# Two-layer network of gated mixer, memory cross-attention and product-key experts

A Trainium2 kernel in raw Bass, and a series of changes to it. Each change is traced through the code, then its result is given.

SP streams each layer's 340 weight slabs through the four slots of `raw`, and the next load of a slot waits for `lo_ready`. For each slab the Scalar engine writes a rounded copy `w_hi`, the Vector engine writes the remainder `w_lo`, and the Tensor engine sums three products of weight and operand parts in PSUM. Most projections leave PSUM through the Scalar engine (`act_evac`) or as Vector additions into the residual `xT` (`dve_evac`), while GpSimd multiplies some early projections by the inverse root mean square `rstd_pre`. All engines but SP run the same loop over `DEPTH` = 2 layers, and counting semaphores such as `raw_loaded`, `hi_ready`, `lo_ready` and `slab_done` order them. After the loop a final norm writes `xn`, which SP stores in two halves.

## The inputs

The reference program's inputs, by name, type and shape:

~~~text
x: float32 [1, 256, 1024]
mem: float32 [1, 256, 1024]
g_mix: float32 [2, 1024]
w_in: float32 [2, 1024, 3592]
b_if: float32 [2, 8]
conv_w: float32 [2, 3, 512]
conv_b: float32 [2, 512]
g_head: float32 [2, 512]
w_out: float32 [2, 1024, 1024]
g_xattn: float32 [2, 1024]
g_mem: float32 [2, 1024]
w_xq: float32 [2, 1024, 1024]
w_xk: float32 [2, 1024, 1024]
w_xv: float32 [2, 1024, 1024]
w_xo: float32 [2, 1024, 1024]
g_ffn: float32 [2, 1024]
w_pq: float32 [2, 1024, 2048]
sub_keys: float32 [2, 8, 2, 128, 128]
u_experts: float32 [2, 16384, 1024]
v_experts: float32 [2, 16384, 1024]
g_final: float32 [1024]
~~~

## The kernel

This version passes the check below. Parts that the changes do not touch are left out, as marked.

~~~python
from contextlib import ExitStack
import concourse.bass as bass
from concourse import mybir
FP32 = mybir.dt.float32
F32R = mybir.dt.float32r
U32 = mybir.dt.uint32
ALU = mybir.AluOpType
ACT = mybir.ActivationFunctionType
AX = mybir.AxisListType
ds = bass.ds
P = 128
D = 1024
KB = D // P
T = 256
TB = T // P
NMEM = 256
DEPTH = 2
EPS = 1e-6
LH = 4
LSTM_SCALE = 128 ** -0.5
XH = 4
X_SCALE = 256 ** -0.5
PH = 8
SETS = 2 * PH
TOPK = 16
NKEYS = 128
LOWEST = -3.4028234663852886e38
IN_SLABS, K_SLABS, OUT_SLABS, Q_SLABS, XV_SLABS, XO_SLABS, PQ_SLABS = 28, 8, 8, 8, 8, 8, 16
U_SLABS = V_SLABS = 128
IN_AT = 0
K1_AT = IN_AT + IN_SLABS
OUT_AT = K1_AT + K_SLABS // 2
K2_AT = OUT_AT + OUT_SLABS
Q_AT = K2_AT + K_SLABS // 2
XV_AT = Q_AT + Q_SLABS
XO_AT = XV_AT + XV_SLABS
PQ_AT = XO_AT + XO_SLABS
U_AT = PQ_AT + PQ_SLABS
V_AT = U_AT + U_SLABS
SLABS = V_AT + V_SLABS
Z_Q, Z_K, Z_V, Z_O, Z_B, Z_U, Z_C = range(0, IN_SLABS, 4)
Z_ORDER = (12, 16, 20, 24, 0, 8, 4)
RING = 4
IN_EV, K_EV = 0, IN_SLABS
Q_EV = K_EV + K_SLABS
PQ_EV = Q_EV + Q_SLABS
U_EV = PQ_EV + PQ_SLABS
ACT_EVS = U_EV + U_SLABS
DVE_EVS = OUT_SLABS + XO_SLABS
G_MIX, G_MEM, G_XATTN, G_FFN = 0, 8, 16, 24
G_HEAD, CONV_W, CONV_B, B_IF, W_IF = 32, 36, 48, 52, 60
N_PARAM = W_IF + KB * 8
USE_MIX, USE_MEM, USE_Y, USE_XATTN, USE_AO, USE_FFN, USES = range(7)
XN_INDEX = {USE_MIX: 0, USE_MEM: 1, USE_Y: 2, USE_XATTN: 3, USE_FFN: 4}
XN_USES = len(XN_INDEX)
PRE_MIX, PRE_FFN = 0, 1
X_PARTS = 4
CHUNKED = 2 * KB
NORM_MIX, NORM_MEM, NORM_XATTN, NORM_FFN, NORMS = range(5)
WHOLE = 2
KEYS_READ = 64
RETRIEVED = 88
ACT_SLOTS, POOL_SLOTS = (0, 2), (1, 3)
GROUPS = T // 4
class Steps:
    def __init__(self, eng, sem):
        self.eng, self.sem, self.n = eng, sem, 0
    def mark(self, ins):
        ins.then_inc(self.sem, 1)
        self.n += 1
    def join(self):
        self.eng.wait_ge(self.sem, self.n)
    def link(self, ins):
        self.mark(ins)
        self.join()
    def restart(self):
        self.join()
        self.eng.sem_clear(self.sem)
        self.n = 0
def trunk(nc, x, mem, slabs, params, sub_keys, out):
    ctx = ExitStack()
    with ctx:
        base = (nc.sbuf_base + 63) // 64 * 64
        limit = nc.sbuf_usable_end
        ctx.enter_context(nc.sbuf_tensor("arena", [P, (limit - base - 64) // 4], FP32))
        top = [base]
        def at(name, offset, shape, dt=FP32):
            return nc.alloc_sbuf_tensor_at(name, shape, dt, offset=offset)
        def sb(name, shape, dt=FP32):
            size = 4
            for n in shape[1:]:
                size *= n
            t = at(name, top[0], shape, dt)
            top[0] += (size + 31) // 32 * 32
            assert top[0] <= limit, name
            return t
# ... lines 97 to 121 left out
        def tmp(name, kib, shape, dt=FP32):
            size = 4
            for n in shape[1:]:
                size *= n
            assert kib * 1024 + size <= NKEYS * T * 4, name
            return at(name, gated_at + int(kib * 1024), shape, dt)
# ... lines 128 to 186 left out
        ps = ctx.enter_context(nc.psum_tensor("ps", [P, 8, 512], FP32))
        def pair(b0, n):
            return ps[:, b0:b0 + n // 2, :].rearrange("p b (i t) -> p (b i) t", i=2)
        def sem(name):
            return ctx.enter_context(nc.semaphore(name))
# ... lines 192 to 220 left out
        def settle(eng):
            eng.sem_inc(settled, 1)
        block = ctx.enter_context(nc.Block())
        @block.sync
        def _(sp):
            def load(j, slab):
                sp.dma_start(raw[:, j, :], slab).then_inc(raw_loaded[j], 16)
            sp.dma_start(xT[:], x).then_inc(x_loaded, 16)
            for j in range(RING):
                load(j, slabs[j])
            with sp.Fori(1, DEPTH * SLABS // RING) as g:
                for j in range(RING):
                    sp.wait_ge(lo_ready, g * RING + (j - RING + 1))
                    load(j, slabs[ds(g * RING + j, 1)].rearrange("o p f -> (o p) f"))
            for j in range(RING):
                sp.wait_ge(lo_ready, DEPTH * SLABS - RING + j + 1)
                load(j, slabs[j])
            for half in range(2):
                sp.wait_ge(out_ready, half + 1)
                sp.dma_start(out[:, 4 * half:4 * half + 4, :], xn[:, 4 * half:4 * half + 4, :]).then_inc(out_stored, 16)
            sp.wait_ge(out_stored, 32)
        @block.gpsimd
        def _(pool):
            nc.gpsimd.memset(ident[:], 0.0).then_inc(const_step, 1)
            nc.gpsimd.memset(ones[:], 1.0).then_inc(const_step, 1)
            nc.gpsimd.memset(eps[:], EPS).then_inc(consts, 1)
            pool.wait_ge(const_step, 2)
            nc.gpsimd.affine_select(out=ident[:], in_=ident[:], compare_op=ALU.not_equal, fill=1.0,
                                    base=0, pattern=[[-1, P]], channel_multiplier=1).then_inc(consts, 1)
            nc.gpsimd.affine_select(out=tri[:], in_=ones[:], compare_op=ALU.is_ge, fill=0.0,
                                    base=0, pattern=[[1, P]], channel_multiplier=-1).then_inc(consts, 1)
            nc.gpsimd.iota(iota[:], [[1, P]], base=0, channel_multiplier=0,
                           allow_small_or_imprecise_dtypes=True).then_inc(consts, 1)
            pool.dma_start(par[:], params[0]).then_inc(par_loaded, 16)
            def scale(dst, count, evacs, xns):
                pool.wait_ge(xn_ready, xns)
                pool.wait_ge(act_evac, evacs)
                for i in range(count):
                    last = nc.gpsimd.tensor_tensor(dst[:, i, :], dst[:, i, :], rstd_pre[:], ALU.mult)
                last.then_inc(scaled, 1)
            with pool.Fori(0, DEPTH) as layer:
                pool.wait_ge(x_ffn, layer * X_PARTS + X_PARTS)
                settle(pool)
                pool.dma_start(memT[:], mem).then_inc(mem_loaded, 16)
                scale(zT, 2 * RING, layer * ACT_EVS + 2 * RING + RING, layer * (2 * XN_USES) + 2 * XN_INDEX[USE_MIX] + 1)
                pool.wait_ge(slab_done, layer * SLABS + XO_AT)
                pool.dma_start(skT[:], sub_keys[ds(layer, 1)].rearrange("o p s k -> (o p) s k")).then_inc(keys_loaded, 16)
                scale(qpT, 2 * RING, layer * ACT_EVS + PQ_EV + 2 * RING + RING, layer * (2 * XN_USES) + 2 * XN_INDEX[USE_FFN] + 1)
                pool.wait_ge(act_ready, (layer + 1) * (2 * USES))
                settle(pool)
                pool.dma_start(par[:], params[ds(layer + 1, 1)].rearrange("o p f -> (o p) f")).then_inc(par_loaded, 16)
                pool.wait_ge(cols_ready, layer + 1)
                pool.wait_ge(slab_done, layer * SLABS + V_AT)
                settle(pool)
                with pool.Fori(0, GROUPS // RING) as g:
                    nc.gpsimd.tensor_copy(cols16[:], colT[:, ds(g * (4 * RING), 4 * RING)]).then_inc(pool_step, 1)
                    pool.wait_ge(pool_step, layer * (GROUPS // RING) + g + 1)
                    for s in POOL_SLOTS:
                        pool.wait_ge(gate_mm, layer * GROUPS + g * RING + s + 1)
                        settle(pool)
                        for i in range(4):
                            last = nc.gpsimd.tensor_scalar(hot_col[:, s, i, :], iota[:],
                                                           cols16[:, 4 * s + i:4 * s + i + 1], None, ALU.is_equal)
                        last.then_inc(hot_col_ready, 1)
                    pool.wait_ge(hot_col_ready, layer * (GROUPS // 2) + g * 2 + 2)
        @block.scalar
        def _(act):
            step = Steps(act, act_step)
            def turn(layer, at0, g, j, evac):
                act.wait_ge(slab_done, layer * SLABS + at0 + g * RING + j + 1)
                if evac is not None:
                    evac(j, g * RING + j).then_inc(act_evac, 1)
                act.wait_ge(raw_loaded[j], (layer * (SLABS // RING) + (at0 // RING + 2) + g) * 16)
                nc.scalar.activation(w_hi[:, j].rearrange("p k c -> p (k c)"), raw[:, j, :],
                                     ACT.Copy).then_inc(hi_ready, 1)
            def group(layer, at0, evac=None, slots=range(RING)):
                for j in slots:
                    turn(layer, at0, 0, j, evac)
            def section(layer, at0, slabs_n, evac=None):
                with act.Fori(0, slabs_n // RING) as g:
                    for j in range(RING):
                        turn(layer, at0, g, j, evac)
            def copy_to(dst, first=0):
                return lambda j, n: nc.scalar.activation(dst[:, ds(n + first, 1), :], ps[:, j:j + 1, 0:T], ACT.Copy)
            def squares(src):
                nc.scalar.activation(sq[:], src[:], ACT.Square, scale=D ** -0.5).then_inc(sq_ready, 1)
            def roots(count, dst=rstd, bank=7):
                act.wait_ge(ms_ready, count)
                nc.scalar.activation(dst[:], ps[:, bank, 0:T], ACT.Sqrt, bias=eps[:]).then_inc(root_ready, 1)
            def pre_part(k, g_col):
                nc.scalar.activation(pre_hi[:, k, :], xT[:, k, :], ACT.Copy,
                                     scale=par[:, g_col + k:g_col + k + 1]).then_inc(pre_hi_ready, 1)
            def x_group(layer, at0, ev, pre=None):
                for n in range(KB):
                    if n < KB - 1:
                        turn(layer, at0 + n // RING * RING, 0, n % RING, None)
                    act.wait_ge(dve_evac, layer * DVE_EVS + ev + RING + n + 1)
                    if pre is not None:
                        pre_part(n, pre)
                    nc.scalar.activation(sq[:, n, :], xT[:, n, :], ACT.Square, scale=D ** -0.5).then_inc(sq_chunk, 1)
                turn(layer, at0 + RING, 0, RING - 1, None)
            def operand_hi(layer, use, free_at=None, dst=act_hi, order=(0, 1)):
                if free_at is not None:
                    act.wait_ge(slab_done, layer * SLABS + free_at)
                for i, half in enumerate(order):
                    act.wait_ge(xn_ready, layer * (2 * XN_USES) + 2 * XN_INDEX[use] + i + 1)
                    nc.scalar.activation(dst[:, 4 * half:4 * half + 4], xn[:, 4 * half:4 * half + 4],
                                         ACT.Copy).then_inc(act_hi_ready, 1)
            act.wait_ge(consts, 4)
            nc.scalar.sem_inc(act_evac, RING)
            for j in range(RING):
                act.wait_ge(raw_loaded[j], 16)
                nc.scalar.activation(w_hi[:, j].rearrange("p k c -> p (k c)"), raw[:, j, :],
                                     ACT.Copy).then_inc(hi_ready, 1)
            with act.Fori(0, DEPTH) as layer:
                act.wait_ge(par_loaded, layer * 16 + 16)
# ... lines 337 to 341 left out
                nc.scalar.activation(wif_hi[:].rearrange("p k c -> p (k c)"), par[:, W_IF:W_IF + KB * 8],
                                     ACT.Copy).then_inc(wif_hi_ready, 1)
                group(layer, Z_Q, copy_to(zT, Z_Q), (0, 1))
                roots(layer * NORMS + NORM_MIX + 1, rstd_pre)
# ... lines 346 to 349 left out
                step.link(nc.scalar.activation(ef[:], nf[:], ACT.Exp))
                nc.scalar.activation(ef[:], ef[:], ACT.Ln, bias=1.0).then_inc(lnf_ready, 1)
                step.restart()
                act.wait_ge(mem_loaded, layer * 16 + 16)
# ... lines 354 to 359 left out
                act.wait_ge(eb_ready, layer + 1)
                nc.scalar.activation(e_row[:], e_row[:], ACT.Exp, scale=-1.0).then_inc(e_ready, 1)
                group(layer, Z_O, copy_to(zT, Z_O), (0, 1))
                act.wait_ge(arg_ready, layer + 1)
                nc.scalar.activation(arg[:], arg[:], ACT.Exp, scale=-1.0).then_inc(dw_ready, 1)
                group(layer, Z_O, copy_to(zT, Z_O), (2, 3))
                act.wait_ge(v_tr, layer + 1)
                nc.scalar.activation(v_nat[:].rearrange("p b h c -> p (b h c)"),
                                     ps[:, 4:6, :].rearrange("p b c -> p (b c)"), ACT.Copy).then_inc(v_nat_ready, 1)
                act.wait_ge(act_evac, layer * ACT_EVS + Z_O + 4 + RING)
                nc.scalar.activation(o_sig[:], zT[:, Z_O:Z_O + 4, :], ACT.Sigmoid).then_inc(o_ready, 1)
                group(layer, Z_B, copy_to(zT, Z_B))
                group(layer, Z_U, copy_to(zT, Z_U))
                act.wait_ge(nd_mm, layer + 1)
                nc.scalar.activation(d2[:].rearrange("p i b h -> p (i b h)"), ps[:, 6, 0:16], ACT.Square,
                                     scale=EPS ** 0.5).then_inc(d2_ready, 1)
                act.wait_ge(hl_ready, layer + 1)
                nc.scalar.activation(hsq[:], hl[:], ACT.Square).then_inc(hsq_ready, 1)
                group(layer, Z_C, copy_to(zT, Z_C), (0, 1))
                act.wait_ge(v2_ready, layer + 1)
                nc.scalar.activation(hroot[:], d2[:, 0], ACT.Sqrt).then_inc(hroot_ready, 1)
                group(layer, Z_C, copy_to(zT, Z_C), (2, 3))
                group(layer, K1_AT, copy_to(kT), (0, 1))
# ... lines 383 to 387 left out
                group(layer, K2_AT, copy_to(kT, 4))
                section(layer, Q_AT, Q_SLABS, copy_to(qT))
                for b in range(TB):
                    act.wait_ge(nmax_ready, layer * TB + b + 1)
                    for i in range(b * XH, (b + 1) * XH):
                        last = nc.scalar.activation(prob[:, i, :], pair(4, 8)[:, i, :], ACT.Exp, bias=nmax[:, i:i + 1],
                                                    scale=X_SCALE, accum_out=rsum[:, i:i + 1])
                    last.then_inc(exp_ready, 1)
                group(layer, XV_AT)
                act.wait_ge(pt_mm, layer + 1)
                nc.scalar.activation(probT[:, 1], pair(6, 4), ACT.Copy).then_inc(pt_act, 1)
                group(layer, XV_AT + RING, slots=(0, 1, 2))
                for half in range(2):
                    act.wait_ge(*((vmem_mm, layer + 1), (slab_done, layer * SLABS + XO_AT))[half])
                    nc.scalar.activation(v_mem[:, 1, half * 512:half * 512 + 512], ps[:, 2 + half, :],
                                         ACT.Copy).then_inc(vmem_act, 1)
                group(layer, XV_AT + RING, slots=(3,))
                for half in range(2):
                    act.wait_ge(xo_mm, layer * 2 + half + 1)
                    nc.scalar.activation(act_hi[:, 4 * half:4 * half + 4], pair(4 + 2 * half, 4),
                                         ACT.Copy).then_inc(act_hi_ready, 1)
                x_group(layer, XO_AT, OUT_SLABS, G_FFN)
                roots(layer * NORMS + NORM_FFN + 1, rstd_pre)
                group(layer, PQ_AT, copy_to(qpT))
                operand_hi(layer, USE_FFN, PQ_AT)
                section(layer, PQ_AT + RING, PQ_SLABS - RING, copy_to(qpT, RING))
                def gelu_to(first):
                    return lambda j, n: nc.scalar.activation(gated[:, ds(n + first, 1), :], ps[:, j:j + 1, 0:T], ACT.Gelu)
                def scores_out(b, dst):
                    act.wait_ge(sc_mm, layer * TB + b + 1)
                    nc.scalar.activation(dst[:].rearrange("p n k -> p (n k)"),
                                         ps[:, 4:8, :].rearrange("p b c -> p (b c)"), ACT.Copy).then_inc(sc_evac, 1)
                scores_out(0, scores0)
                section(layer, U_AT, RING, gelu_to(0))
# ... lines 422 to 430 left out
                def gated_hi(j, n):
                    nc.scalar.activation(act_hi[:, j:j + 1, :], gated[:, n, :], ACT.Copy).then_inc(ga_hi_ready, 1)
                act.wait_ge(cols_ready, layer + 1)
                settle(act)
# ... lines 435 to 451 left out
                with act.Fori(0, V_SLABS // RING - 1) as g:
                    for j in range(RING):
                        act.wait_ge(slab_done, layer * SLABS + V_AT + g * RING + j + 1)
                        act.wait_ge(raw_loaded[j], (layer * (SLABS // RING) + (V_AT // RING + 2) + g) * 16)
                        nc.scalar.activation(w_hi[:, j].rearrange("p k c -> p (k c)"), raw[:, j, :],
                                             ACT.Copy).then_inc(hi_ready, 1)
                        gated_hi(j, ds(g * RING + RING + j, 1))
                def next_layers(j):
                    act.wait_ge(slab_done, layer * SLABS + SLABS - RING + j + 1)
                    act.wait_ge(raw_loaded[j], (layer + 1) * (SLABS // RING * 16) + 16)
                    nc.scalar.activation(w_hi[:, j].rearrange("p k c -> p (k c)"), raw[:, j, :],
                                         ACT.Copy).then_inc(hi_ready, 1)
                for j in range(RING - 1):
                    next_layers(j)
                act.wait_ge(y_done, layer * 3 + 2)
                nc.scalar.activation(y_nat[1][:, 0, :], ps[:, 2, :], ACT.Copy).then_inc(y_act_ready, 1)
                act.wait_ge(slab_done, layer * SLABS + SLABS)
                nc.scalar.activation(y_nat[1][:, 1, :], ps[:, 3, :], ACT.Copy).then_inc(y_act_ready, 1)
                next_layers(RING - 1)
            for k in range(KB):
                if k % 2 == 0:
                    act.wait_ge(x_ffn, DEPTH * X_PARTS + k // 2 + 1)
                nc.scalar.activation(sq[:, k, :], xT[:, k, :], ACT.Square, scale=D ** -0.5).then_inc(sq_chunk, 1)
            roots(DEPTH * NORMS + 1, bank=0)
        @block.vector
        def _(dve):
            step = Steps(dve, dve_step)
            def lo_part(layer, at0, g, j):
                dve.wait_ge(hi_ready, layer * SLABS + at0 + g * RING + j + 1)
                nc.vector.tensor_tensor(w_lo[:, j].rearrange("p k c -> p (k c)"), raw[:, j, :],
                                        w_hi[:, j].rearrange("p k c -> p (k c)").bitcast(FP32),
                                        ALU.subtract).then_inc(lo_ready, 1)
            def group(layer, at0, slots=range(RING)):
                for j in slots:
                    lo_part(layer, at0 + RING, 0, j)
            def pre_rest(layer, use, k, g_col):
                dve.wait_ge(pre_hi_ready, layer * (2 * KB) + use * KB + k + 1)
                nc.vector.scalar_tensor_tensor(pre_lo[:, k, :], xT[:, k, :], par[:, g_col + k:g_col + k + 1],
                                               pre_hi[:, k, :].bitcast(FP32), ALU.mult, ALU.subtract).then_inc(pre_ready, 1)
            def x_group(layer, at0, pre=None):
                for n in range(KB):
                    dve.wait_ge(slab_done, layer * SLABS + at0 + n + 1)
                    add_to_x(n % RING, n).then_inc(dve_evac, 1)
                    if n < KB - 1:
                        lo_part(layer, at0 + RING + n // RING * RING, 0, n % RING)
                    if pre is not None:
                        pre_rest(layer, PRE_FFN, n, pre)
                lo_part(layer, at0 + 2 * RING, 0, RING - 1)
            def section(layer, at0, slabs_n, evac=None):
                with dve.Fori(0, slabs_n // RING) as g:
                    for j in range(RING):
                        if evac is not None:
                            dve.wait_ge(slab_done, layer * SLABS + at0 + g * RING + j + 1)
                            evac(j, g * RING + j).then_inc(dve_evac, 1)
                        lo_part(layer, at0 + RING, g, j)
            def add_to_x(j, n):
                return nc.vector.tensor_tensor(xT[:, ds(n, 1), :], xT[:, ds(n, 1), :], ps[:, j:j + 1, 0:T], ALU.add)
            def norm(src, g_col, norm_count, half_done, rstd=rstd):
                dve.wait_ge(root_ready, norm_count)
                step.link(nc.vector.reciprocal(rstd[:], rstd[:]))
                for half in range(2):
                    for k in range(4 * half, 4 * half + 4):
                        last = nc.vector.scalar_tensor_tensor(xn[:, k, :], src[:, k, :], g_col[:, k:k + 1], rstd[:],
                                                              ALU.mult, ALU.mult)
                    half_done(last)
            def operand_lo(layer, use, hi=act_hi, lo=act_lo, order=(0, 1)):
                for i, half in enumerate(order):
                    h = slice(4 * half, 4 * half + 4)
                    dve.wait_ge(act_hi_ready, layer * (2 * USES) + 2 * use + i + 1)
                    nc.vector.tensor_tensor(lo[:, h], pair(4 + 2 * half, 4) if use == USE_AO else xn[:, h],
                                            hi[:, h].bitcast(FP32), ALU.subtract).then_inc(act_ready, 1)
            def to_xn(ins):
                ins.then_inc(xn_ready, 1)
# ... lines 525 to 533 left out
            with dve.Fori(0, DEPTH) as layer:
# ... lines 535 to 592 left out
                step.mark(nc.vector.scalar_tensor_tensor(d2[:, 0], d2[:, 0], 1e-30, d2[:, 1], ALU.max, ALU.max))
                dve.wait_ge(act_evac, layer * ACT_EVS + Z_U + 4 + RING)
                step.link(nc.vector.tensor_tensor(u_pad[:, :, 2:T + 2], zT[:, Z_U:Z_U + 4, :], zT[:, Z_B:Z_B + 4, :], ALU.mult))
                group(layer, Z_C, (0, 1))
# ... lines 597 to 621 left out
                last.then_inc(xn_ready, 1)
                dve.wait_ge(act_evac, layer * ACT_EVS + K_EV + RING)
                nc.vector.tensor_tensor(xn[:, 0:4, :], conv[:], zT[:, Z_C:Z_C + 4, :], ALU.mult).then_inc(xn_ready, 1)
                group(layer, K1_AT, (0, 1))
# ... lines 626 to 633 left out
                for b, h in enumerate(blocks):
                    dve.wait_ge(xs_mm, layer * TB + b + 1)
                    step.link(nc.vector.tensor_reduce(rmax[:, h], pair(4, 8)[:, h], AX.X, ALU.max))
                    nc.vector.tensor_scalar(nmax[:, h], rmax[:, h], -X_SCALE, None, ALU.mult).then_inc(nmax_ready, 1)
                for b, h in enumerate(blocks):
                    dve.wait_ge(exp_ready, layer * TB + b + 1)
                    step.link(nc.vector.reciprocal(rinv[:, h], rsum[:, h]))
                    nc.vector.tensor_tensor(prob[:, h], prob[:, h], rinv[:, h].unsqueeze(2).to_broadcast([P, XH, NMEM]),
                                            ALU.mult).then_inc(prob_ready, 1)
                group(layer, XV_AT)
                dve.wait_ge(pt_mm, layer + 1)
                nc.vector.tensor_copy(probT[:, 0], pair(4, 4)).then_inc(pt_dve, 1)
                group(layer, XV_AT + RING, (0, 1, 2))
                for half in range(2):
                    dve.wait_ge(*((vmem_mm, layer + 1), (slab_done, layer * SLABS + XO_AT))[half])
                    nc.vector.tensor_copy(v_mem[:, 0, half * 512:half * 512 + 512], ps[:, half, :]).then_inc(vmem_dve, 1)
                group(layer, XV_AT + RING, (3,))
                operand_lo(layer, USE_AO)
                x_group(layer, XO_AT, G_FFN)
                norm(xT, par[:, G_FFN:G_FFN + 8], layer * NORMS + NORM_FFN + 1, to_xn, rstd_pre)
                group(layer, PQ_AT)
                operand_lo(layer, USE_FFN)
                section(layer, PQ_AT + RING, PQ_SLABS - RING)
                def slab(i):
                    lo_part(layer, U_AT + i - i % RING, 0, i % RING)
                def top16(first, second, beside):
                    rows = (first, second)
                    for src, _, v, _ in rows:
                        step.mark(nc.vector.max(v[:, 0:8], src))
# ... lines 663 to 747 left out
                def hot(n, s):
                    dve.wait_ge(gate_mm, layer * GROUPS + n + 1)
                    if s in ACT_SLOTS:
                        last = nc.vector.tensor_tensor(hot_row[:, s], iota[:].unsqueeze(1).to_broadcast([P, 4, P]),
                                                       rowT[:, ds(n * 4, 4)].unsqueeze(2).to_broadcast([P, 4, P]),
                                                       ALU.is_equal)
                    else:
                        for i in range(4):
                            t = n * 4 + i
                            last = nc.vector.tensor_scalar(hot_row[:, s, i, :], iota[:], rowT[:, ds(t, 1)],
                                                           gateT[:, ds(t, 1)], ALU.is_equal, ALU.mult)
                    last.then_inc(hot_row_ready, 1)
                def gate(n, s, final=False):
                    dve.wait_ge(gate_mm, layer * GROUPS + n + 1 + RING)
                    g4 = gated[:, :, ds(n * 4, 4)].rearrange("p i t -> p t i")
                    return nc.vector.tensor_tensor(g4, g4, ps[:, 4 + s, :].rearrange("p (t i) -> p t i", t=4), ALU.mult)
                dve.wait_ge(slab_done, layer * SLABS + V_AT)
                hot(0, 0)
                hot(1, 1)
                dve.wait_ge(act_evac, (layer + 1) * ACT_EVS + RING)
                settle(dve)
                with dve.Fori(0, GROUPS // RING - 1) as g:
# ... lines 770 to 778 left out
                def gated_lo(j, n, ready):
                    dve.wait_ge(ga_hi_ready, ready)
                    nc.vector.tensor_tensor(act_lo[:, j:j + 1, :], gated[:, n, :], act_hi[:, j:j + 1, :].bitcast(FP32),
                                            ALU.subtract).then_inc(ga_ready, 1)
                for j in range(RING):
                    gated_lo(j, slice(j, j + 1), layer * V_SLABS + j + 1)
                with dve.Fori(0, V_SLABS // RING - 1) as g:
                    for j in range(RING):
                        lo_part(layer, V_AT + RING, g, j)
                        gated_lo(j, ds(g * RING + RING + j, 1), layer * V_SLABS + g * RING + RING + j + 1)
                for j in range(RING - 1):
                    lo_part(layer, SLABS, 0, j)
                for half in range(2):
                    dve.wait_ge(y_done, layer * 3 + 2 * half + 1)
                    nc.vector.tensor_copy(y_nat[0][:, half, :], ps[:, half, :]).then_inc(y_ready, 1)
                for m in range(X_PARTS):
                    dve.wait_ge(y_mm, layer * 2 + m // 2 + 1)
                    nc.vector.tensor_tensor(xT[:, 2 * m:2 * m + 2, :], xT[:, 2 * m:2 * m + 2, :],
                                            pair(4, 8)[:, 2 * m:2 * m + 2, :], ALU.add).then_inc(x_ffn, 1)
                lo_part(layer, SLABS, 0, RING - 1)
                step.restart()
            dve.wait_ge(par_loaded, DEPTH * 16 + 16)
            norm(xT, par[:, G_MIX:G_MIX + 8], DEPTH * NORMS + 1, lambda ins: ins.then_inc(out_ready, 1))
        @block.tensor
        def _(pe):
            PARTS = ((w_hi, act_hi), (w_lo, act_hi), (w_hi, act_lo))
            def slab_product(j, hi, lo, before=None):
                for k in range(KB):
                    if before is not None:
                        before(k)
                    for i, (w, a) in enumerate(((w_hi, hi), (w_lo, hi), (w_hi, lo))):
                        last = nc.tensor.matmul(ps[:, j, 0:T], w[:, j, k, :], a[:, k, :],
                                                start=(k == 0 and i == 0), stop=(k == KB - 1 and i == 2))
                last.then_inc(slab_done, 1)
            def project(layer, at0, slabs_n, evac, ev_at, ev_per_layer):
                settle(pe)
                with pe.Fori(0, slabs_n // RING) as g:
                    for j in range(RING):
                        pe.wait_ge(lo_ready, layer * SLABS + at0 + g * RING + j + 1)
                        pe.wait_ge(evac, layer * ev_per_layer + ev_at + g * RING + j + 1)
                        slab_product(j, act_hi, act_lo)
            def group(layer, at0, ev_at, hi=act_hi, lo=act_lo, slots=range(RING), before=None):
                for j in slots:
                    pe.wait_ge(lo_ready, layer * SLABS + at0 + j + 1)
                    pe.wait_ge(act_evac, layer * ACT_EVS + ev_at + j + 1)
                    slab_product(j, hi, lo, before if j == 0 else None)
            def mean_square(sq_count):
                pe.wait_ge(sq_ready, sq_count)
                for k in range(KB):
                    last = nc.tensor.matmul(ps[:, 7, 0:T], ones[:], sq[:, k, :], start=(k == 0), stop=(k == KB - 1))
                last.then_inc(ms_ready, 1)
            def chunk(layer, ev_at, k, bank=7):
                pe.wait_ge(sq_chunk, layer * CHUNKED + ev_at + k + 1)
                last = nc.tensor.matmul(ps[:, bank, 0:T], ones[:], sq[:, k, :], start=(k == 0), stop=(k == KB - 1))
                if k == KB - 1:
                    last.then_inc(ms_ready, 1)
            def x_group(layer, at0, ev_at, before=None):
                for n in range(KB):
                    pe.wait_ge(lo_ready, layer * SLABS + at0 + n + 1)
                    pe.wait_ge(dve_evac, layer * DVE_EVS + ev_at + n + 1)
                    slab_product(n % RING, act_hi, act_lo, before if n == 0 else None)
                    if n:
                        chunk(layer, ev_at, n - 1)
            def operand(layer, use):
                pe.wait_ge(act_ready, layer * (2 * USES) + 2 * use + 2)
            nc.tensor.sem_inc(gate_mm, RING)
            pe.wait_ge(consts, 4)
            with pe.Fori(0, DEPTH) as layer:
                def pre_chunk(k):
                    pe.wait_ge(pre_ready, layer * (2 * KB) + PRE_MIX * KB + k + 1)
# ... lines 849 to 864 left out
                nc.tensor.matmul(ps[:, 6, 4:8], tri[:], ls[:, 1, :], start=True, stop=False)
                nc.tensor.matmul(ps[:, 6, 4:8], ones[:], ls[:, 0, :], start=False, stop=True).then_inc(cum_ready, 1)
                mean_square(layer * WHOLE + 2)
                group(layer, Z_V, Z_V, slots=(1, 2, 3))
# ... lines 869 to 873 left out
                group(layer, Z_O, Z_O, slots=(0, 1))
                pe.wait_ge(root_ready, layer * NORMS + NORM_MEM + 1)
                pe.wait_ge(eb_ready, layer + 1)
                for h in range(LH):
# ... lines 878 to 924 left out
                operand(layer, USE_Y)
                pe.wait_ge(act_evac, layer * ACT_EVS + K_EV + 4 + RING)
                x_group(layer, OUT_AT, 0)
                chunk(layer, 0, KB - 1)
# ... lines 929 to 931 left out
                project(layer, Q_AT, Q_SLABS, act_evac, Q_EV, ACT_EVS)
                pe.wait_ge(act_evac, layer * ACT_EVS + PQ_EV + RING)
                for b in range(TB):
                    for h in range(XH):
# ... lines 936 to 939 left out
                def memory_values(n):
                    pe.wait_ge(lo_ready, layer * SLABS + XV_AT + n + 1)
                    for half in range(2):
                        for b in range(2):
                            for i, (w, a) in enumerate(((w_hi, mem_hi), (w_lo, mem_hi), (w_hi, mem_lo))):
                                last = nc.tensor.matmul(ps[:, 2 * b + half, :], a[:, n, b * P:(b + 1) * P],
                                                        w[:, n % RING, 4 * half:4 * half + 4, :].rearrange("p k c -> p (k c)"),
                                                        start=(n == 0 and i == 0), stop=(n == KB - 1 and i == 2))
                        if n == KB - 1 and half == 0:
                            last.then_inc(vmem_mm, 1)
                    last.then_inc(slab_done, 1)
                for n in range(4):
                    memory_values(n)
# ... lines 953 to 971 left out
                def ao_half(k):
                    if k % 4 == 0:
                        pe.wait_ge(act_ready, layer * (2 * USES) + 2 * USE_AO + k // 4 + 1)
                x_group(layer, XO_AT, OUT_SLABS, ao_half)
                pe.wait_ge(dve_evac, (layer + 1) * DVE_EVS + RING)
                def pre_chunk(k):
                    if k == KB - 1:
                        chunk(layer, OUT_SLABS, KB - 1)
                    pe.wait_ge(pre_ready, layer * (2 * KB) + PRE_FFN * KB + k + 1)
                group(layer, PQ_AT, PQ_EV, pre_hi, pre_lo, before=pre_chunk)
                group(layer, PQ_AT + RING, PQ_EV + RING, pre_hi, pre_lo)
                operand(layer, USE_FFN)
                project(layer, PQ_AT + 2 * RING, PQ_SLABS - 2 * RING, act_evac, PQ_EV + 2 * RING, ACT_EVS)
                pe.wait_ge(act_evac, layer * ACT_EVS + U_EV + RING)
                pe.wait_ge(keys_loaded, layer * 16 + 16)
                pe.wait_ge(scaled, layer * 2 + 2)
                def scores(b):
                    for n in range(SETS):
                        last = nc.tensor.matmul(ps[:, 4 + n // 4, (n % 4) * P:(n % 4 + 1) * P],
                                                qpT[:, n, b * P:(b + 1) * P], skT[:, n, :], start=True, stop=True)
                    last.then_inc(sc_mm, 1)
                scores(0)
# ... lines 994 to 1004 left out
                with pe.Fori(0, GROUPS // RING) as g:
                    for s in range(RING):
                        n = g * RING + s
                        pe.wait_ge(hot_act_ready if s in ACT_SLOTS else hot_col_ready,
                                   layer * (GROUPS // 2) + g * 2 + s // 2 + 1)
                        pe.wait_ge(hot_row_ready, layer * GROUPS + n + 1)
# ... lines 1011 to 1014 left out
                def expert_out(n, j, first=False, final=False):
                    pe.wait_ge(lo_ready, layer * SLABS + V_AT + n + 1)
                    pe.wait_ge(ga_ready, layer * V_SLABS + n + 1)
                    for half in range(2):
                        for b in range(TB):
                            for i, (w, a) in enumerate(PARTS):
                                last = nc.tensor.matmul(ps[:, 2 * b + half, :], a[:, j, b * P:(b + 1) * P],
                                                        w[:, j, 4 * half:4 * half + 4, :].rearrange("p k c -> p (k c)"),
                                                        start=(first and i == 0), stop=(final and i == 2))
                            if final and half + b < 2:
                                last.then_inc(y_done, 1)
                    last.then_inc(slab_done, 1)
                pe.wait_ge(act_evac, (layer + 1) * ACT_EVS + RING)
                for j in range(RING):
                    expert_out(j, j, first=(j == 0))
# ... lines 1030 to 1034 left out
                for half in range(2):
                    for b in range(TB):
                        pe.wait_ge((y_ready, y_act_ready)[b], layer * 2 + half + 1)
                        for c in range(4):
                            last = nc.tensor.transpose(pair(4, 8)[:, 4 * half + c, b * P:(b + 1) * P],
                                                       y_nat[b][:, half, c * P:(c + 1) * P], ident[:])
                    last.then_inc(y_mm, 1)
            for k in range(KB):
                chunk(DEPTH, 0, k, bank=0)
def kernel(x, mem, g_mix, w_in, b_if, conv_w, conv_b, g_head, w_out, g_xattn, g_mem,
           w_xq, w_xk, w_xv, w_xo, g_ffn, w_pq, sub_keys, u_experts, v_experts, g_final):
    import numpy as np
    import concourse.bacc as bacc
    from concourse.bass_utils import run_bass_kernel_spmd
    def col(a):
        return np.asarray(a).reshape(DEPTH, -1, P).transpose(0, 2, 1)
    def slab(w):
        w = np.asarray(w)
        return w.reshape(DEPTH, KB, P, -1, P).transpose(0, 3, 2, 1, 4).reshape(DEPTH, -1, P, D)
    w_in = np.asarray(w_in)
    cols = IN_SLABS * P
    z, k = slab(w_in[:, :, :cols]), slab(w_xk)
    parts = [z[:, at:at + 4] for at in Z_ORDER]
    parts += [k[:, 0:4], slab(w_out), k[:, 4:8], slab(w_xq), np.asarray(w_xv).reshape(DEPTH, KB, P, D),
              slab(w_xo), slab(w_pq),
             np.asarray(u_experts).reshape(DEPTH, NKEYS, NKEYS, KB, P).transpose(0, 1, 4, 3, 2).reshape(DEPTH, NKEYS, P, D),
             np.asarray(v_experts).reshape(DEPTH, NKEYS, P, D)]
    slabs = np.concatenate(parts, axis=1).reshape(DEPTH * SLABS, P, D)
    w_if = w_in[:, :, cols:].reshape(DEPTH, KB, P, 8).transpose(0, 2, 1, 3).reshape(DEPTH, P, KB * 8)
    cw = np.asarray(conv_w)
    params = np.zeros((DEPTH + 1, P, N_PARAM), np.float32)
    params[DEPTH, :, G_MIX:G_MIX + KB] = np.asarray(g_final).reshape(KB, P).T
    params[:DEPTH] = np.concatenate([col(g_mix), col(g_mem), col(g_xattn), col(g_ffn), col(g_head),
                             col(cw.reshape(DEPTH, -1)), col(conv_b),
                             np.broadcast_to(np.asarray(b_if)[:, None, :], (DEPTH, P, 8)), w_if], axis=2)
    arrays = {
        "x": np.asarray(x)[0].reshape(T, KB, P).transpose(2, 1, 0),
        "mem": np.asarray(mem)[0].reshape(NMEM, KB, P).transpose(2, 1, 0),
        "slabs": slabs,
        "params": params,
        "sub_keys": np.asarray(sub_keys).reshape(DEPTH, SETS, NKEYS, P).transpose(0, 3, 1, 2),
    }
    arrays = {name: np.ascontiguousarray(a) for name, a in arrays.items()}
    nc = bacc.Bacc("TRN2", target_bir_lowering=False, num_devices=1)
    args = [nc.dram_tensor(name, a.shape, FP32, kind="ExternalInput").ap() for name, a in arrays.items()]
    out = nc.dram_tensor("out", (P, KB, T), FP32, kind="ExternalOutput").ap()
    trunk(nc, *args, out)
    got = run_bass_kernel_spmd(nc, [arrays], core_ids=[0]).results[0]["out"]
    return got.transpose(2, 1, 0).reshape(1, T, D)
~~~

## The check

Each version is built for the chip and then run in the instruction-level simulator with its race detector on. The run must end, and the outputs must be finite and agree with the reference within bounds. A version can fail by a data race (a PSUM bank conflict among them), a semaphore race, a deadlock, NaN or inf, wrong values, a read of memory that it has not written, or a refusal by the build. The simulator fills memory that was never written with NaN and refuses most reads of bytes that still belong to an earlier tile.

## Change 1, to the kernel above

~~~diff
--- before.py
+++ after.py
@@ -312,13 +312,11 @@
                                      scale=par[:, g_col + k:g_col + k + 1]).then_inc(pre_hi_ready, 1)
             def x_group(layer, at0, ev, pre=None):
                 for n in range(KB):
-                    if n < KB - 1:
-                        turn(layer, at0 + n // RING * RING, 0, n % RING, None)
                     act.wait_ge(dve_evac, layer * DVE_EVS + ev + RING + n + 1)
                     if pre is not None:
                         pre_part(n, pre)
                     nc.scalar.activation(sq[:, n, :], xT[:, n, :], ACT.Square, scale=D ** -0.5).then_inc(sq_chunk, 1)
-                turn(layer, at0 + RING, 0, RING - 1, None)
+                    turn(layer, at0 + n // RING * RING, 0, n % RING, None)
             def operand_hi(layer, use, free_at=None, dst=act_hi, order=(0, 1)):
                 if free_at is not None:
                     act.wait_ge(slab_done, layer * SLABS + free_at)
@@ -456,18 +454,17 @@
                         nc.scalar.activation(w_hi[:, j].rearrange("p k c -> p (k c)"), raw[:, j, :],
                                              ACT.Copy).then_inc(hi_ready, 1)
                         gated_hi(j, ds(g * RING + RING + j, 1))
-                def next_layers(j):
+                for half in range(2):
+                    if half == 0:
+                        act.wait_ge(y_done, layer * 3 + 2)
+                    else:
+                        act.wait_ge(slab_done, layer * SLABS + SLABS)
+                    nc.scalar.activation(y_nat[1][:, half, :], ps[:, 2 + half, :], ACT.Copy).then_inc(y_act_ready, 1)
+                for j in range(RING):
                     act.wait_ge(slab_done, layer * SLABS + SLABS - RING + j + 1)
                     act.wait_ge(raw_loaded[j], (layer + 1) * (SLABS // RING * 16) + 16)
                     nc.scalar.activation(w_hi[:, j].rearrange("p k c -> p (k c)"), raw[:, j, :],
                                          ACT.Copy).then_inc(hi_ready, 1)
-                for j in range(RING - 1):
-                    next_layers(j)
-                act.wait_ge(y_done, layer * 3 + 2)
-                nc.scalar.activation(y_nat[1][:, 0, :], ps[:, 2, :], ACT.Copy).then_inc(y_act_ready, 1)
-                act.wait_ge(slab_done, layer * SLABS + SLABS)
-                nc.scalar.activation(y_nat[1][:, 1, :], ps[:, 3, :], ACT.Copy).then_inc(y_act_ready, 1)
-                next_layers(RING - 1)
             for k in range(KB):
                 if k % 2 == 0:
                     act.wait_ge(x_ffn, DEPTH * X_PARTS + k // 2 + 1)
~~~

In the Scalar engine's `x_group` each `turn` but the last, which is already there, moves behind the square of its slab, and at the layer's end the two `y_nat[1]` copies move ahead of all four `w_hi` copies. Two things are to be checked: whether every `dve_evac` count that `x_group` awaits is reached without a `hi_ready` increment queued behind that wait, and whether `y_done` and `slab_done` reach the copies' counts without the next layer's `hi_ready` increments.

For slab n the Scalar engine awaits `dve_evac` at `ev + RING + n + 1`, which `add_to_x` of slab n raises. Ahead of that add in the Vector order stand `lo_part` and `pre_rest` of slabs 0 to n-1. They need turns and `pre_part` calls 0 to n-1, all issued in earlier Scalar iterations. The add's own `slab_done` needs `w_lo` of slab n, made for n >= 4 after turn n-4, and ahead of that product stand the chunks up to n-2, fed by the squares up to n-2, and the wait for add n-4. No `hi_ready` behind the wait is used, and `turn` n then awaits a `slab_done` that add n has already seen.

`expert_out` with `final` raises `y_done` after banks 0, 2 and 1 and `slab_done` after bank 3. Its last slab needs `lo_ready` at `layer * SLABS + 340`. The 31-trip Scalar loop, ahead of both copies, makes `w_hi` up to that slab. The next layer's `hi_ready` feeds only `lo_part(layer, SLABS, 0, j)`, which no remaining `expert_out` needs. Both copies' counts arrive, and the four `w_hi` copies follow.

Verdict: it passes the check.

Result: the version passed the check.

## Change 2, on top of change 1

~~~diff
--- before.py
+++ after.py
@@ -265,7 +265,7 @@
                 scale(zT, 2 * RING, layer * ACT_EVS + 2 * RING + RING, layer * (2 * XN_USES) + 2 * XN_INDEX[USE_MIX] + 1)
                 pool.wait_ge(slab_done, layer * SLABS + XO_AT)
                 pool.dma_start(skT[:], sub_keys[ds(layer, 1)].rearrange("o p s k -> (o p) s k")).then_inc(keys_loaded, 16)
-                scale(qpT, 2 * RING, layer * ACT_EVS + PQ_EV + 2 * RING + RING, layer * (2 * XN_USES) + 2 * XN_INDEX[USE_FFN] + 1)
+                scale(qpT, RING, layer * ACT_EVS + PQ_EV + RING + RING, layer * (2 * XN_USES) + 2 * XN_INDEX[USE_FFN] + 1)
                 pool.wait_ge(act_ready, (layer + 1) * (2 * USES))
                 settle(pool)
                 pool.dma_start(par[:], params[ds(layer + 1, 1)].rearrange("o p f -> (o p) f")).then_inc(par_loaded, 16)
@@ -394,12 +394,11 @@
                 group(layer, XV_AT)
                 act.wait_ge(pt_mm, layer + 1)
                 nc.scalar.activation(probT[:, 1], pair(6, 4), ACT.Copy).then_inc(pt_act, 1)
-                group(layer, XV_AT + RING, slots=(0, 1, 2))
+                group(layer, XV_AT + RING)
                 for half in range(2):
                     act.wait_ge(*((vmem_mm, layer + 1), (slab_done, layer * SLABS + XO_AT))[half])
                     nc.scalar.activation(v_mem[:, 1, half * 512:half * 512 + 512], ps[:, 2 + half, :],
                                          ACT.Copy).then_inc(vmem_act, 1)
-                group(layer, XV_AT + RING, slots=(3,))
                 for half in range(2):
                     act.wait_ge(xo_mm, layer * 2 + half + 1)
                     nc.scalar.activation(act_hi[:, 4 * half:4 * half + 4], pair(4 + 2 * half, 4),
@@ -489,11 +488,9 @@
                 for n in range(KB):
                     dve.wait_ge(slab_done, layer * SLABS + at0 + n + 1)
                     add_to_x(n % RING, n).then_inc(dve_evac, 1)
-                    if n < KB - 1:
-                        lo_part(layer, at0 + RING + n // RING * RING, 0, n % RING)
                     if pre is not None:
                         pre_rest(layer, PRE_FFN, n, pre)
-                lo_part(layer, at0 + 2 * RING, 0, RING - 1)
+                    lo_part(layer, at0 + RING + n // RING * RING, 0, n % RING)
             def section(layer, at0, slabs_n, evac=None):
                 with dve.Fori(0, slabs_n // RING) as g:
                     for j in range(RING):
@@ -640,16 +637,16 @@
                 group(layer, XV_AT)
                 dve.wait_ge(pt_mm, layer + 1)
                 nc.vector.tensor_copy(probT[:, 0], pair(4, 4)).then_inc(pt_dve, 1)
-                group(layer, XV_AT + RING, (0, 1, 2))
+                group(layer, XV_AT + RING)
                 for half in range(2):
                     dve.wait_ge(*((vmem_mm, layer + 1), (slab_done, layer * SLABS + XO_AT))[half])
                     nc.vector.tensor_copy(v_mem[:, 0, half * 512:half * 512 + 512], ps[:, half, :]).then_inc(vmem_dve, 1)
-                group(layer, XV_AT + RING, (3,))
                 operand_lo(layer, USE_AO)
                 x_group(layer, XO_AT, G_FFN)
                 norm(xT, par[:, G_FFN:G_FFN + 8], layer * NORMS + NORM_FFN + 1, to_xn, rstd_pre)
-                group(layer, PQ_AT)
+                group(layer, PQ_AT, (0, 1))
                 operand_lo(layer, USE_FFN)
+                group(layer, PQ_AT, (2, 3))
                 section(layer, PQ_AT + RING, PQ_SLABS - RING)
                 def slab(i):
                     lo_part(layer, U_AT + i - i % RING, 0, i % RING)
@@ -783,8 +780,6 @@
                     for j in range(RING):
                         lo_part(layer, V_AT + RING, g, j)
                         gated_lo(j, ds(g * RING + RING + j, 1), layer * V_SLABS + g * RING + RING + j + 1)
-                for j in range(RING - 1):
-                    lo_part(layer, SLABS, 0, j)
                 for half in range(2):
                     dve.wait_ge(y_done, layer * 3 + 2 * half + 1)
                     nc.vector.tensor_copy(y_nat[0][:, half, :], ps[:, half, :]).then_inc(y_ready, 1)
@@ -792,7 +787,8 @@
                     dve.wait_ge(y_mm, layer * 2 + m // 2 + 1)
                     nc.vector.tensor_tensor(xT[:, 2 * m:2 * m + 2, :], xT[:, 2 * m:2 * m + 2, :],
                                             pair(4, 8)[:, 2 * m:2 * m + 2, :], ALU.add).then_inc(x_ffn, 1)
-                lo_part(layer, SLABS, 0, RING - 1)
+                for j in range(RING):
+                    lo_part(layer, SLABS, 0, j)
                 step.restart()
             dve.wait_ge(par_loaded, DEPTH * 16 + 16)
             norm(xT, par[:, G_MIX:G_MIX + 8], DEPTH * NORMS + 1, lambda ins: ins.then_inc(out_ready, 1))
@@ -976,9 +972,8 @@
                         chunk(layer, OUT_SLABS, KB - 1)
                     pe.wait_ge(pre_ready, layer * (2 * KB) + PRE_FFN * KB + k + 1)
                 group(layer, PQ_AT, PQ_EV, pre_hi, pre_lo, before=pre_chunk)
-                group(layer, PQ_AT + RING, PQ_EV + RING, pre_hi, pre_lo)
                 operand(layer, USE_FFN)
-                project(layer, PQ_AT + 2 * RING, PQ_SLABS - 2 * RING, act_evac, PQ_EV + 2 * RING, ACT_EVS)
+                project(layer, PQ_AT + RING, PQ_SLABS - RING, act_evac, PQ_EV + RING, ACT_EVS)
                 pe.wait_ge(act_evac, layer * ACT_EVS + U_EV + RING)
                 pe.wait_ge(keys_loaded, layer * 16 + 16)
                 pe.wait_ge(scaled, layer * 2 + 2)
~~~

The second four `PQ` slabs go from `pre_hi`/`pre_lo` to `act_hi`/`act_lo`, `scale` covers `RING` slabs of `qpT`, and several `turn` and `lo_part` calls are regrouped. Two things are to be checked: whether exactly the `qpT` slabs made from `pre_hi` are multiplied by `rstd_pre`, and whether the regrouped waits on `hi_ready`, `act_hi_ready` and `slab_done` can all be met in each engine's order.

The Tensor engine makes the products for `qpT` slabs 0 to 3 by `group(layer, PQ_AT, PQ_EV, pre_hi, pre_lo, before=pre_chunk)`, and slabs 4 to 15 by `project(layer, PQ_AT + RING, ...)` from `act_hi` and `act_lo`, whose source `xn` already holds the factor. `scale(qpT, RING, ...)` rewrites slabs 0 to 3. With the starting count of `RING`, `PQ_EV + RING + RING` is the fourth evacuation, and `xn_ready` follows the reciprocal in `rstd_pre`. Each slab gets the factor once.

The Scalar `group(layer, PQ_AT, copy_to(qpT))` awaits `slab_done` up to `PQ_AT + 4`, for which the Vector `x_group` has already made `w_lo`. `operand_hi` then needs `xn_ready`, posted by `norm` ahead of slots `(0, 1)`, so `operand_lo` is served. Inside `x_group` both engines handle the `pre` part before the slab. Slot 3 of `group(layer, XV_AT + RING)` needs `slab_done` at `XO_AT`, which `memory_values` raises without any `v_mem` copy. At the layer's end the transposes await `y_ready` and `y_act_ready`, both ahead of the next layer's slabs. Every wait is met.

Verdict: it passes the check.

Result: the version passed the check.

## Change 3, on top of change 2

~~~diff
--- before.py
+++ after.py
@@ -405,8 +405,9 @@
                                          ACT.Copy).then_inc(act_hi_ready, 1)
                 x_group(layer, XO_AT, OUT_SLABS, G_FFN)
                 roots(layer * NORMS + NORM_FFN + 1, rstd_pre)
-                group(layer, PQ_AT, copy_to(qpT))
+                group(layer, PQ_AT, copy_to(qpT), (0, 1))
                 operand_hi(layer, USE_FFN, PQ_AT)
+                group(layer, PQ_AT, copy_to(qpT), (2, 3))
                 section(layer, PQ_AT + RING, PQ_SLABS - RING, copy_to(qpT, RING))
                 def gelu_to(first):
                     return lambda j, n: nc.scalar.activation(gated[:, ds(n + first, 1), :], ps[:, j:j + 1, 0:T], ACT.Gelu)
@@ -644,9 +645,8 @@
                 operand_lo(layer, USE_AO)
                 x_group(layer, XO_AT, G_FFN)
                 norm(xT, par[:, G_FFN:G_FFN + 8], layer * NORMS + NORM_FFN + 1, to_xn, rstd_pre)
-                group(layer, PQ_AT, (0, 1))
+                group(layer, PQ_AT)
                 operand_lo(layer, USE_FFN)
-                group(layer, PQ_AT, (2, 3))
                 section(layer, PQ_AT + RING, PQ_SLABS - RING)
                 def slab(i):
                     lo_part(layer, U_AT + i - i % RING, 0, i % RING)
@@ -780,6 +780,8 @@
                     for j in range(RING):
                         lo_part(layer, V_AT + RING, g, j)
                         gated_lo(j, ds(g * RING + RING + j, 1), layer * V_SLABS + g * RING + RING + j + 1)
+                for j in range(RING - 1):
+                    lo_part(layer, SLABS, 0, j)
                 for half in range(2):
                     dve.wait_ge(y_done, layer * 3 + 2 * half + 1)
                     nc.vector.tensor_copy(y_nat[0][:, half, :], ps[:, half, :]).then_inc(y_ready, 1)
~~~

The Scalar engine's `operand_hi` moves between two halves of `group(layer, PQ_AT, ...)`, the Vector engine's `operand_lo` moves behind its whole group, and a loop of `lo_part(layer, SLABS, 0, j)` is added before the `y_nat[0]` copies. Two things are to be checked: whether `act_hi_ready` and `hi_ready` arrive in an order both engines can follow, and whether `lo_ready` rises once per slab in each layer.

The Scalar engine raises `hi_ready` to `PQ_AT + 5` and `PQ_AT + 6`, runs `operand_hi`, then raises it to `PQ_AT + 8`. `operand_hi` needs `xn_ready`, which `norm` posts ahead of the Vector group, and turns 2 and 3 need products whose `w_lo` came from `x_group`. The Vector group takes all four slabs and finds `act_hi_ready` already on its way, so this order closes no circle.

`SLABS` is 340. In layer 0 the added loop calls `lo_part(layer, SLABS, 0, 0)`, raising `lo_ready` from 340 to 341. SP at g = 86, j = 0 awaits `g * RING + (j - RING + 1)` = 341 and loads slab 344 into `raw[:, 0, :]`. The loop over `range(RING)` after the `x_ffn` adds is still there and calls the same `lo_part` again. Its only wait, `hi_ready` >= 341, rests on the load of slab 340, and nothing orders its read of `raw[:, 0, :]` with the new load.

`lo_ready` also rises 343 times per layer, so later Tensor waits pass three slabs early. That concerns products of the next layer, behind this read.

Verdict: it fails with a data race.

Result: the version failed with a data race.

~~~text
RaceCondition: Single-core race (core 0)
READ(raw_49) without proper synchronization with prior op WRITE(raw_49) that updates raw_loaded0 to 1392, but this READ only waited on raw_loaded0 >= 1376. The prior op is SDMA packets on HWDGE queue of SP (qSPDynamicHW) engines 0,1,2,3,4,5,6,7,8,9,10,11,12,13,14,15 (#345 on engine 0).
Prior Instruction I-154 :  SP DMACopy out=[dt.float32@raw_49_set:[[4096, 128], [1, 1024]], R64[SP_bcreg0_lo:SP_bcreg0_hi]] in=[dt.float32@slabs_set:R[SP_tmp_152][[1024, 128], [1, 1024]], R64[SP_bcreg0_lo:SP_bcreg0_hi]] queue=qSPDynamicHW mode=Copy oob_is_err=True cce_op=AluOpType.bypass single_packet=False ant_dge_precooked=True  update:S[raw_loaded0]+=16
[cut]
~~~

## Change 4, to the kernel above

~~~diff
--- before.py
+++ after.py
@@ -265,7 +265,7 @@
                 scale(zT, 2 * RING, layer * ACT_EVS + 2 * RING + RING, layer * (2 * XN_USES) + 2 * XN_INDEX[USE_MIX] + 1)
                 pool.wait_ge(slab_done, layer * SLABS + XO_AT)
                 pool.dma_start(skT[:], sub_keys[ds(layer, 1)].rearrange("o p s k -> (o p) s k")).then_inc(keys_loaded, 16)
-                scale(qpT, 2 * RING, layer * ACT_EVS + PQ_EV + 2 * RING + RING, layer * (2 * XN_USES) + 2 * XN_INDEX[USE_FFN] + 1)
+                scale(qpT, RING, layer * ACT_EVS + PQ_EV + RING + RING, layer * (2 * XN_USES) + 2 * XN_INDEX[USE_FFN] + 1)
                 pool.wait_ge(act_ready, (layer + 1) * (2 * USES))
                 settle(pool)
                 pool.dma_start(par[:], params[ds(layer + 1, 1)].rearrange("o p f -> (o p) f")).then_inc(par_loaded, 16)
~~~

GpSimd's `scale` call on `qpT` now covers `RING` slabs instead of `2 * RING`, and its `act_evac` count drops by `RING`. Two things are to be checked: whether every `qpT` slab that the Tensor engine makes from `pre_hi` and `pre_lo` is multiplied by `rstd_pre` before `scores` reads it, and whether the new `act_evac` count covers the evacuation of every slab that `scale` rewrites.

The Tensor engine makes eight `PQ` slabs from the unnormalized operand: `group(layer, PQ_AT, PQ_EV, pre_hi, pre_lo, before=pre_chunk)` feeds `qpT` slabs 0 to 3 and `group(layer, PQ_AT + RING, PQ_EV + RING, pre_hi, pre_lo)` feeds slabs 4 to 7. `pre_part` and `pre_rest` form `xT` times the `G_FFN` column, with no root mean square in it, and `copy_to(qpT)` evacuates the products unchanged. `scale` runs `for i in range(count)` with count 4, so it multiplies slabs 0 to 3 only. Slabs 8 to 15 come from `act_hi`, whose source `xn` holds the factor. Slabs 4 to 7 reach `scores` without it.

`act_evac` starts at `RING`, so `PQ_EV + RING + RING` is the fourth evacuation of the section. It covers slabs 0 to 3, all that `scale` now rewrites. `scaled` still rises twice per layer, so `pe.wait_ge(scaled, layer * 2 + 2)` passes and every engine runs on in order. `scores` multiplies `qpT[:, n, ...]` for all 16 sets, so sets 4 to 7 have scores off by each token's root mean square, and the expert weights built on them are wrong.

Verdict: it gives wrong values.

Result: the version gave wrong values.

~~~text
output 0 (1, 256, 1024): relative error 2.702e-01 (under 2e-2 is asked for); farthest at (0, 104, 255): 12.412832260131836 for -6.611216068267822
~~~

## Change 5, on top of change 2

~~~diff
--- before.py
+++ after.py
@@ -304,9 +304,9 @@
                 return lambda j, n: nc.scalar.activation(dst[:, ds(n + first, 1), :], ps[:, j:j + 1, 0:T], ACT.Copy)
             def squares(src):
                 nc.scalar.activation(sq[:], src[:], ACT.Square, scale=D ** -0.5).then_inc(sq_ready, 1)
-            def roots(count, dst=rstd, bank=7):
+            def roots(count, dst=rstd):
                 act.wait_ge(ms_ready, count)
-                nc.scalar.activation(dst[:], ps[:, bank, 0:T], ACT.Sqrt, bias=eps[:]).then_inc(root_ready, 1)
+                nc.scalar.activation(dst[:], ps[:, 7, 0:T], ACT.Sqrt, bias=eps[:]).then_inc(root_ready, 1)
             def pre_part(k, g_col):
                 nc.scalar.activation(pre_hi[:, k, :], xT[:, k, :], ACT.Copy,
                                      scale=par[:, g_col + k:g_col + k + 1]).then_inc(pre_hi_ready, 1)
@@ -405,8 +405,9 @@
                                          ACT.Copy).then_inc(act_hi_ready, 1)
                 x_group(layer, XO_AT, OUT_SLABS, G_FFN)
                 roots(layer * NORMS + NORM_FFN + 1, rstd_pre)
-                group(layer, PQ_AT, copy_to(qpT))
+                group(layer, PQ_AT, copy_to(qpT), (0, 1))
                 operand_hi(layer, USE_FFN, PQ_AT)
+                group(layer, PQ_AT, copy_to(qpT), (2, 3))
                 section(layer, PQ_AT + RING, PQ_SLABS - RING, copy_to(qpT, RING))
                 def gelu_to(first):
                     return lambda j, n: nc.scalar.activation(gated[:, ds(n + first, 1), :], ps[:, j:j + 1, 0:T], ACT.Gelu)
@@ -468,7 +469,7 @@
                 if k % 2 == 0:
                     act.wait_ge(x_ffn, DEPTH * X_PARTS + k // 2 + 1)
                 nc.scalar.activation(sq[:, k, :], xT[:, k, :], ACT.Square, scale=D ** -0.5).then_inc(sq_chunk, 1)
-            roots(DEPTH * NORMS + 1, bank=0)
+            roots(DEPTH * NORMS + 1)
         @block.vector
         def _(dve):
             step = Steps(dve, dve_step)
@@ -820,9 +821,9 @@
                 for k in range(KB):
                     last = nc.tensor.matmul(ps[:, 7, 0:T], ones[:], sq[:, k, :], start=(k == 0), stop=(k == KB - 1))
                 last.then_inc(ms_ready, 1)
-            def chunk(layer, ev_at, k, bank=7):
+            def chunk(layer, ev_at, k):
                 pe.wait_ge(sq_chunk, layer * CHUNKED + ev_at + k + 1)
-                last = nc.tensor.matmul(ps[:, bank, 0:T], ones[:], sq[:, k, :], start=(k == 0), stop=(k == KB - 1))
+                last = nc.tensor.matmul(ps[:, 7, 0:T], ones[:], sq[:, k, :], start=(k == 0), stop=(k == KB - 1))
                 if k == KB - 1:
                     last.then_inc(ms_ready, 1)
             def x_group(layer, at0, ev_at, before=None):
@@ -1032,7 +1033,7 @@
                                                        y_nat[b][:, half, c * P:(c + 1) * P], ident[:])
                     last.then_inc(y_mm, 1)
             for k in range(KB):
-                chunk(DEPTH, 0, k, bank=0)
+                chunk(DEPTH, 0, k)
 def kernel(x, mem, g_mix, w_in, b_if, conv_w, conv_b, g_head, w_out, g_xattn, g_mem,
            w_xq, w_xk, w_xv, w_xo, g_ffn, w_pq, sub_keys, u_experts, v_experts, g_final):
     import numpy as np
~~~

The final norm's sum of squares and its root move from bank 0 to bank 7 of `ps`, and `operand_hi` moves between two halves of the Scalar engine's `PQ_AT` group. Two things are to be checked: whether all reads of bank 7 by the `x_ffn` adds are finished before `chunk(DEPTH, 0, 0)` writes it, and whether `act_hi_ready` and `hi_ready` arrive in an order the Vector engine can follow.

`pair(4, 8)` places two 256-column blocks in each of banks 4 to 7, so the Vector add for m reads bank 4 + m, and m = 3 reads bank 7. Each add raises `x_ffn` once. Two layers give 8 counts while the final Scalar waits run from 9 to 12, so four counts precede the loop and 9 is the add m = 0 of the last layer. Square k = 0 awaits exactly 9 and raises `sq_chunk` to 33. `chunk(DEPTH, 0, 0)` awaits only that 33 before it writes `ps[:, 7, 0:T]`. The adds m = 1, 2 and 3 can still be outstanding, and nothing orders the bank 7 read of m = 3 before this write. The Trainium skill's PSUM page states that two engines on one bank and quadrant at once are not arbitrated and raise an error.

At the second place both engines now follow one order: slots `(0, 1)`, the operand, slots `(2, 3)`. `operand_hi` needs `xn_ready`, posted by `norm` ahead of the Vector group, so that place holds. The unordered bank 7 accesses remain.

Verdict: it fails with a data race.

Result: the version failed with a data race.

~~~text
PsumBankConflict: PSUM bank conflict (core 0): PE WRITE(ps) and the earlier DVE READ(ps) both use PSUM bank 7, partitions 0-31, and nothing orders them: the earlier instruction is DVE instruction #2222 and engine PE is only synchronized with DVE instructions through #2219. Two engines may not access one 2048-byte PSUM bank within the same 32-partition quadrant at the same time, reads included and whether or not their bytes overlap (here partitions 0-127 on DVE and 0-127 on PE): the bank is one single-ported RAM per partition and the hardware does not arbitrate. On trn2 the NEFF runs to completion and NRT reports TRAINIUM_NC_ERROR_TYPE_PSUM_COLLISION (NRT_EXEC_COMPLETED_WITH_ERR, code 1004), a colliding read can return corrupted data and a colliding Activation or DVE write is mostly dropped; measured for every pairing of a PE write, an Activation read or write and a DVE read or write in one block, clean across quadrants and across banks. Order the two with a semaphore wait, or put them on different banks. (neuron-cc's scheduler fences such pairs, in a pass concourse does not run; Tile serializes the accesses to each PSUM bank.)
[cut]
~~~

## Change 6, on top of change 1

~~~diff
--- before.py
+++ after.py
@@ -312,11 +312,13 @@
                                      scale=par[:, g_col + k:g_col + k + 1]).then_inc(pre_hi_ready, 1)
             def x_group(layer, at0, ev, pre=None):
                 for n in range(KB):
+                    if n < KB - 1:
+                        turn(layer, at0 + n // RING * RING, 0, n % RING, None)
                     act.wait_ge(dve_evac, layer * DVE_EVS + ev + RING + n + 1)
                     if pre is not None:
                         pre_part(n, pre)
                     nc.scalar.activation(sq[:, n, :], xT[:, n, :], ACT.Square, scale=D ** -0.5).then_inc(sq_chunk, 1)
-                    turn(layer, at0 + n // RING * RING, 0, n % RING, None)
+                turn(layer, at0 + RING, 0, RING - 1, None)
             def operand_hi(layer, use, free_at=None, dst=act_hi, order=(0, 1)):
                 if free_at is not None:
                     act.wait_ge(slab_done, layer * SLABS + free_at)
~~~

In the Scalar engine's `x_group` each `turn` but the last moves back ahead of the wait on `dve_evac`, while the `y_nat[1]` copies stay ahead of the next layer's `w_hi` copies. Two things are to be checked: whether every `slab_done` and `raw_loaded` count these turns await is reached without later Scalar work, and whether the Vector engine's `lo_part` and `pre_rest` can follow the resulting `hi_ready` and `pre_hi_ready` order.

`turn` n for n below 7 awaits `slab_done` at `at0 + n + 1`. The product of slab n needs `lo_ready` at `at0 + n + 1`, made for n >= 4 by `lo_part` n-4 after turn n-4. It needs `dve_evac` at `ev_at + n + 1`, which with the offset of `RING` means add n-4. It stands behind chunk n-2, which needs square n-2. All that Scalar work lies in iterations before n. The slot's `raw_loaded` is for slab `at0 + n + 4`, which SP loads once `lo_ready` reaches `at0 + n + 1`, true before the product. The last turn follows square 7 and awaits `slab_done` at `at0 + 8`, which add 7 has seen.

On the Vector engine add n raises the count that the Scalar engine awaits, then `lo_part` takes `hi_ready` at `at0 + n + 5`, raised by turn n ahead of that wait. `pre_rest` n takes `pre_part` n, issued directly after it. For n = 7 `pre_rest` comes first and the final `lo_part` awaits `at0 + 12`, raised by the last turn. The two orders agree at every n, and neither engine waits on work the other holds back.

Verdict: it passes the check.

Result: the version passed the check.
